# A change to a kernel

A Trainium2 kernel in raw Bass. Each change is traced through the code before it is run; then its result is given, and at the end why.

## The inputs

From the reference program:

~~~python
D_MODEL = 1024
BATCH = 1
SEQ = 512
DEPTH = 2
DEC_BATCH = 8
DEC_SEQ = 8
PAST_LEN = 4096
PAGE_SIZE = 128
HEAD_DIM = 64
HG_HEADS = 4
HG_DK = 64
HG_DV = 64
ATT_HEADS = 6
GLA_HEADS = 6
GLA_DK = 32
GLA_DV = 64
GLA_GATE_RANK = 16
GLA_TAU = 16.0
MIX_WIDTH = HG_HEADS * HG_DV + ATT_HEADS * HEAD_DIM + GLA_HEADS * GLA_DV
D_FF = 4 * D_MODEL
D_PLE = 256
ROPE_THETA = 500000.0
ROT_FRACTION = 4
DILATED_PATTERNS = ((128, 1), (512, 4), (2048, 16))
MAX_WINDOW = 2048
QUERY_BLOCK = 128
RECUR_CHUNK = 64
EPS = 1e-6
IN_SPLITS = (HG_HEADS * HG_DK, HG_HEADS * HG_DK, HG_HEADS * HG_DV, HG_HEADS * HG_DV,
             ATT_HEADS * HEAD_DIM, ATT_HEADS * HEAD_DIM, ATT_HEADS * HEAD_DIM,
             GLA_HEADS * GLA_DK, GLA_HEADS * GLA_DK, GLA_HEADS * GLA_DV, GLA_GATE_RANK, GLA_HEADS * GLA_DV)
D_IN = sum(IN_SPLITS)
kernel_name = 'hybrid_hgrn2_dilated_gla_decode_step'
_drawn_inputs = setup_inputs
def setup_inputs(seed: int = 0) -> dict:
    key = jax.random.key(seed)
    ks = jax.random.split(key, 24)
    f32 = jnp.float32
    win = min(MAX_WINDOW, PAST_LEN)
    def nrm(k, shape, scale):
        return jax.random.normal(k, shape, f32) * scale
    def gain(k, n):
        return 1.0 + 0.1 * jax.random.normal(k, (DEPTH, n), f32)
    return {
        'x_prompt': nrm(ks[0], (BATCH, SEQ, D_MODEL), 1.0),
        'x_sample': nrm(ks[1], (DEC_BATCH, DEC_SEQ, D_MODEL), 1.0),
        'state_hgrn': nrm(ks[2], (DEPTH, DEC_BATCH, HG_HEADS, HG_DK, HG_DV), 0.5),
        'state_gla': nrm(ks[3], (DEPTH, DEC_BATCH, GLA_HEADS, GLA_DK, GLA_DV), 0.5),
        'cache_k': nrm(ks[4], (DEPTH, DEC_BATCH, win, ATT_HEADS, HEAD_DIM), 1.0),
        'cache_v': nrm(ks[5], (DEPTH, DEC_BATCH, win, ATT_HEADS, HEAD_DIM), 1.0),
        'p_prompt': nrm(ks[6], (DEPTH, BATCH, SEQ, D_PLE), 1.0),
        'p_sample': nrm(ks[7], (DEPTH, DEC_BATCH, DEC_SEQ, D_PLE), 1.0),
        'norm_pre_mix': gain(ks[8], D_MODEL),
        'w_in': nrm(ks[9], (DEPTH, D_MODEL, D_IN), D_MODEL ** -0.5),
        'hgrn_lb': nrm(ks[10], (DEPTH, HG_HEADS * HG_DK), 0.5),
        'hgrn_norm': gain(ks[11], HG_HEADS * HG_DV),
        'attn_norm': gain(ks[12], ATT_HEADS * HEAD_DIM),
        'gla_w_gate2': nrm(ks[13], (DEPTH, GLA_GATE_RANK, GLA_HEADS * GLA_DK), GLA_GATE_RANK ** -0.5),
        'gla_b_gate': nrm(ks[14], (DEPTH, GLA_HEADS * GLA_DK), 0.1),
        'gla_norm': gain(ks[15], GLA_HEADS * GLA_DV),
        'w_out': nrm(ks[16], (DEPTH, MIX_WIDTH, D_MODEL), MIX_WIDTH ** -0.5),
        'norm_post_mix': gain(ks[17], D_MODEL),
        'norm_pre_mlp': gain(ks[18], D_MODEL),
        'w_up': nrm(ks[19], (DEPTH, D_MODEL, D_FF), D_MODEL ** -0.5),
        'w_down': nrm(ks[20], (DEPTH, D_FF, D_MODEL), D_FF ** -0.5),
        'norm_post_mlp': gain(ks[21], D_MODEL),
        'w_ple_gate': nrm(ks[22], (DEPTH, D_MODEL, D_MODEL), D_MODEL ** -0.5),
        'w_ple': nrm(ks[23], (DEPTH, D_PLE, D_MODEL), D_PLE ** -0.5),
    }
def setup_inputs(seed=0):
    import zlib
    import numpy as np
    out = dict(_drawn_inputs(seed))
    spreads = {}
    factors = {}
    for name, (base, spread) in spreads.items():
        noise = np.random.default_rng([zlib.crc32(name.encode()), seed]).standard_normal(out[name].shape)
        drawn = base * np.exp(spread * noise) if base else spread * noise
        out[name] = __import__('jax').numpy.asarray(drawn.astype(out[name].dtype))
    for name, factor in factors.items():
        out[name] = (out[name] * factor).astype(out[name].dtype)
    return out
~~~

## The kernel

This version passes the check below. Parts that the changes do not touch are left out, as marked.

~~~python
import math
from contextlib import ExitStack
import numpy as np
import concourse.bass as bass
from concourse import mybir
from concourse.alu_op_type import AluOpType as ALU
F32 = mybir.dt.float32
F32R = mybir.dt.float32r
U32 = mybir.dt.uint32
ACT = mybir.ActivationFunctionType
AX_X = mybir.AxisListType.X
P = 128
D_MODEL, DEPTH = 1024, 2
SEQ, DEC_BATCH, DEC_SEQ = 512, 8, 8
NEW = DEC_BATCH * DEC_SEQ
T = SEQ + NEW
HALF = T // 2
KT = D_MODEL // P
D_FF = 4 * D_MODEL
FT = D_FF // P
# ... lines 21 to 32 left out
ROWS = 96
# ... lines 34 to 38 left out
R_OUT = R_IN2 + len(IN2)
R_PLE = R_OUT + KT
R_UP = R_PLE + 2
R_GATE = R_UP + 2 * FT
UNITS = R_GATE + KT
CHUNKS = FT // KT
RAW = 4
SPLITS = 3
SPLIT = list(range(R_PLE)) + list(range(R_UP, UNITS))
HEADS = 10
HEAD_AT = [(0, 0, 64), (0, 64, 64), (1, 0, 64), (1, 64, 64)] + \
          [(2, 32 * j, 32) for j in range(4)] + [(3, 0, 32), (3, 32, 32)]
GROUPS = [(0, 2), (1, 3), (4, 8), (5, 9), (6,), (7,)]
SLOT = {h: i for i, h in enumerate([h for g in GROUPS for h in g])}
FIRST_SLOT = [sum(len(g) for g in GROUPS[:i]) for i in range(len(GROUPS))]
LEVELS = [0, 1, 2, 4, 8, 16, 32]
SMALL = [l for l, h in enumerate(LEVELS) if 2 * h <= DEC_SEQ]
# ... lines 56 to 67 stand in the diff
XORDER = [0, 1, 5, 6, 7, 2, 3, 4]
EARLY, AHEAD = 5, 2
def slot_of(r):
    return r % RAW
def former(r):
    return max((q for q in range(r) if slot_of(q) == slot_of(r)), default=None)
def loads(r):
    return sum(slot_of(q) == slot_of(r) for q in range(RAW, r + 1))
# ... lines 76 to 85 left out
C_EPS = C_SCALE + 1
C_END = C_EPS + 1
W_PRE, W_MIX, W_MLP, W_DOWN, W_O = 0, 8, 16, 24, 32
# ... lines 89 to 92 left out
W_END = W_G2 + 2 * P
# ... lines 94 to 145 left out
        self.eng, self.sem, self.n = eng, sem, 0
# ... lines 147 to 154 left out
def build(nc, x_t, consts, params, w_first, p_t, s0_in, w_units, ck, cv,
          y_out, kp_out, kn_out, vp_out, vn_out, ck_out, cv_out, sp_out, ss_out):
    with ExitStack() as ctx:
        def sb(name, cols):
            return ctx.enter_context(nc.sbuf_tensor(name, [P, cols], F32))
        sems = []
        def sem(name):
            sems.append(ctx.enter_context(nc.semaphore(name)))
            return sems[-1]
# ... lines 164 to 172 left out
        par = sb("par", W_END)
        ebl_sb = sb("ebl", 4 * 16)
        small = sb("small", 64)
        H = h_sb[:, :].rearrange("p (k t) -> p k t", k=KT)
        X = x_sb[:, :].rearrange("p (k t) -> p k t", k=KT)
# ... lines 178 to 182 left out
        EPS_C = con[:, C_EPS:C_EPS + 1]
        NMAX, SUM, REC = small[:, 0:4], small[:, 4:8], small[:, 8:12]
        NMAXS, SUMS, RECS = small[:, 12:15], small[:, 15:16], small[:, 16:18]
        LB, OMLB, LBT = small[:, 20:22], small[:, 22:24], small[:, 24:32]
        pair = [ctx.enter_context(nc.psum_tensor(f"pair{i}", [P, 2, 512], F32)) for i in range(4)]
        bank = [pair[i // 2][:, i % 2] for i in range(8)]
        def home(name):
            return pair[2 if name in APART else Q[name] % 2]
# ... lines 191 to 199 left out
        x_hi, x_split, u_sq, u_hi, u_split = (sem(n) for n in ("x_hi", "x_split", "u_sq", "u_hi", "u_split"))
# ... lines 201 to 204 left out
        lin_mm, lin_ev = sem("lin_mm"), sem("lin_ev")
        act_steps, dve_steps, pool_steps = sem("act_steps"), sem("dve_steps"), sem("pool_steps")
        sq_pre, acc_pre, xn_ready, rs_ready = sem("sq_pre"), sem("acc_pre"), sem("xn_ready"), sem("rs_ready")
        acc_ready = sem("acc_ready")
# ... lines 209 to 223 left out
        pt_mm, pt_ev = sem("pt_mm"), sem("pt_ev")
        k_landed, v_landed = [[sem(f"{n}_landed{i}") for i in range(2)] for n in "kv"]
        ss_mm, ss_max, ss_exp, ss_p = sem("ss_mm"), sem("ss_max"), sem("ss_exp"), sem("ss_p")
        sp_mm, sp_ev, so_mm, os_ev, st_mm, so_ev = (sem(n) for n in ("sp_mm", "sp_ev", "so_mm", "os_ev", "st_mm", "so_ev"))
        so_mm_h, so_read, rso_ready, pv_mm, pv_ev = (sem(n) for n in ("so_mm_h", "so_read", "rso_ready", "pv_mm", "pv_ev"))
        sqa, att_ready = sem("sqa"), sem("att_ready")
# ... lines 230 to 235 stand in the diff
        assert last - first + 1 == len(sems)
        def used_up(r):
            if r < R_V:
                return lin_mm, Q[IN1[r]] + 1
            if r < R_IN2:
                return v_used, r - R_V + 1
            if r < R_OUT:
                return lin_mm, Q[IN2[r - R_IN2]] + 1
            if r < R_PLE:
                return lin_mm, Q[f"out{r - R_OUT}"] + 1
            if r < R_UP:
                return side_mm, D[f"ple{4 * (r - R_PLE) + 3}"] + 1
            if r < R_GATE:
                c, j = divmod(r - R_UP, 2 * KT)
                return (lin_mm, Q[f"up{c * KT + j}"] + 1) if j < KT else (side_mm, D[f"down{c}{j - KT}"] + 1)
            return lin_mm, Q[f"gate{r - R_GATE}"] + 1
        def freed(r):
            return (w_split, SPLIT.index(r) + 1) if r in SPLIT else used_up(r)
# ... lines 254 to 270 left out
        with nc.Block() as block:
            @block.sync
            def _(sp):
                sp.dma_start(h_sb[:, :], x_t).then_inc(s_x, 16)
                sp.dma_start(con[:, :], consts).then_inc(s_con, 16)
                sp.dma_start(par[:, :], params[0]).then_inc(s_par0, 16)
# ... lines 277 to 280 left out
            def _(act):
                act.wait_ge(s_x, 16)
                for k in range(KT):
                    nc.scalar.activation(X[:, k], H[:, k], ACT.Square).then_inc(s_sq, 1)
            @block.vector
            def _(dve):
                for k in range(1, KT):
# ... lines 288 to 290 left out
                    nc.vector.tensor_tensor(X[:, 0], X[:, 0], X[:, k], ALU.add).then_inc(s_acc, 1)
        with nc.Fori(0, DEPTH) as layer:
# ... lines 293 to 317 left out
            I_OUT = SPLIT.index(R_OUT)
            I_UP = I_OUT + KT
# ... lines 320 to 324 left out
            with nc.Block() as block:
# ... lines 326 to 349 left out
                XH, XL = (v[:, :].rearrange("p (k t) -> p k t", k=KT) for v in (xnh_sb, xnl_sb))
                SUM_PRE = X[:, 0]
                RS = at(9728, T)
# ... lines 353 to 382 left out
                def _(sp):
# ... lines 384 to 401 left out
                    sp.wait_ge(lin_mm, Q[IN2[-1]] + 1)
# ... lines 403 to 431 left out
                def _(pool):
                    pool.wait_ge(lin_mm, 2)
# ... lines 434 to 436 left out
                    for h in range(HEADS):
                        if h == 0:
                            pool.wait_ge(qi_ready, 1)
                            pool.wait_ge(lin_ev, Q["vs1"] + 1)
# ... lines 441 to 443 left out
                        nc.gpsimd.tensor_tensor(
                            vx, V[0:NEW, TT, v_cols(h):v_cols(h) + 64].rearrange("p (a v) -> p a v", a=1).to_broadcast([NEW, DEC_BATCH, 64]),
                            con[0:NEW, C_BATCH:C_BATCH + DEC_BATCH].rearrange("p (b a) -> p b a", a=1).to_broadcast([NEW, DEC_BATCH, 64]),
                            ALU.mult).then_inc(vx_ready, 1)
# ... lines 448 to 451 left out
                    nc.gpsimd.tensor_tensor(GATES[:, 0:2], GATES[:, 0:2], PT_IN, ALU.mult).then_inc(gate_ready, 1)
                    pool.wait_ge(gate_sig, 2)
                    nc.gpsimd.tensor_tensor(GATES[:, 2:5], GATES[:, 2:5], LV[0][:, 0:3], ALU.mult).then_inc(gate_ready, 1)
# ... lines 455 to 466 left out
                def _(pe):
                    def claim(name):
                        q = Q[name]
                        if q >= 2:
                            pe.wait_ge(lin_ev, q - 1)
                        return pair[q % 2]
                    ps = claim("sum_pre")
# ... lines 474 to 476 left out
                    mm.then_inc(lin_mm, 1)
# ... lines 478 to 487 left out
                    pe.wait_ge(w_split, TOGETHER)
                    for s in range(KT + BEHIND[-1]):
                        if s < KT:
                            pe.wait_ge(x_split, s + 1)
                        for u, lag in enumerate(BEHIND):
                            if 0 <= s - lag < KT:
                                mm = steps(home(IN1[u]), w_hi_part(u), w_lo_part(u), s - lag)
                                if s - lag == KT - 1:
                                    mm.then_inc(lin_mm, 1)
                    for i, name in enumerate(IN1):
                        if i < TOGETHER:
                            continue
                        ps = claim(name)
# ... lines 501 to 504 left out
                        mm.then_inc(lin_mm, 1)
                        if name == "hq0":
                            pe.wait_ge(s_par0, 16)
                            pe.wait_ge(lin_ev, Q["gq1"] + 1)
                            for z in range(2):
                                ps = claim(f"z{z}")
# ... lines 511 to 513 left out
                                mm.then_inc(lin_mm, 1)
                    for g in range(2):
                        ps = claim(f"vs{g}")
                        for j in range(4):
                            i = R_V + 4 * g + j
                            pe.wait_ge(w_split, i + 1)
                            for tt in (TT, 0, 1, 2, 3):
# ... lines 521 to 530 left out
                                if tt == TT and j == 3:
                                    mm.then_inc(lin_mm, 1)
                            mm.then_inc(v_used, 1)
                    def project(n, lo=0, hi=6 * KT):
# ... lines 535 to 548 left out
                        if hi == 6 * KT:
                            mm.then_inc(lin_mm, 1)
                    def total(name, lhsT, tiles, ready):
                        ps = claim(name)
                        pe.wait_ge(*ready)
                        for half in range(2):
                            for i, t in enumerate(tiles):
                                mm = nc.tensor.matmul(ps[:, half, 0:HALF], lhsT, t[:, half * HALF:(half + 1) * HALF],
                                                      start=i == 0, stop=i == len(tiles) - 1)
                        mm.then_inc(lin_mm, 1)
# ... lines 559 to 644 left out
                    def partners(i):
                        pe.wait_ge(lin_ev, Q[IN2[5 + i]] + 1)
# ... lines 647 to 846 left out
                    pe.wait_ge(w_split, I_OUT + AHEAD)
                    pe.wait_ge(x_split, KT + EARLY)
# ... lines 849 to 857 left out
                def _(act):
                    st = Steps(act, act_steps)
                    A = nc.scalar.activation
                    def two(ap):
                        return ap.rearrange("p (a t) -> p a t", a=2)
                    def evac(name, dst, func=ACT.Copy, **kw):
                        act.wait_ge(lin_mm, Q[name] + 1)
                        A(two(dst), home(name)[:, :, 0:HALF], func, **kw).then_inc(lin_ev, 1)
                    def leading(dst, src, done):
                        return A(dst, src, ACT.Copy).then_inc(done, 1)
                    def split_w(i):
                        if i < RAW:
                            act.wait_ge(s_w0[i], 16)
                        else:
                            act.wait_ge(w_landed[slot_of(i)], 16 * loads(i))
                        if w_former(i) is not None:
                            act.wait_ge(*used_up(w_former(i)))
                        leading(w_hi_part(i), raw(i), w_hi)
# ... lines 876 to 878 left out
                    act.wait_ge(lin_mm, Q["sum_pre"] + 1)
                    A(two(RS), pair[Q["sum_pre"] % 2][:, :, 0:HALF], ACT.Ln, scale=1.0 / D_MODEL, bias=EPS_C).then_inc(lin_ev, 1)
                    act.wait_ge(lin_ev, Q["sum_pre"] + 1)
                    A(RS, RS, ACT.Exp, scale=-0.5).then_inc(rs_ready, 1)
# ... lines 883 to 886 left out
                    A(LBT[:, 2:6], LBT[:, 2:6], ACT.Exp).then_inc(lb_exp, 1)
# ... lines 888 to 890 left out
                    act.wait_ge(lin_ev, Q["hf1"] + 1)
# ... lines 892 to 902 left out
                    act.wait_ge(lin_ev, Q["z1"] + 1)
# ... lines 904 to 906 left out
                    A(LV[1][:, 2:4], LV[1][:, 2:4], ACT.Ln, bias=1.0).then_inc(z_log, 1)
                    act.wait_ge(f_ready, 1)
                    A(LV[0][:, 0:2], LV[0][:, 0:2], ACT.Ln).then_inc(g_ready, 1)
# ... lines 910 to 916 left out
                    A(LV[1], B, ACT.Exp).then_inc(eb_exp, 1)
                    split_w(11)
                    act.wait_ge(kd_diff, 2)
                    A(LV[0], LV[0], ACT.Exp).then_inc(kd_exp, 1)
                    split_w(12)
                    split_w(13)
                    for g in range(2):
                        act.wait_ge(v_used, 4 * (g + 1))
                        A(V[0:NEW, TT, 512 * g:512 * g + 512], pair[Q[f"vs{g}"] % 2][P - NEW:P, 0, :], ACT.Copy).then_inc(lin_ev, 1)
                        for tt in range(TT):
                            A(V[:, tt, 512 * g:512 * g + 512], bank[4 + tt], ACT.Copy).then_inc(v_ev, 1)
# ... lines 928 to 932 left out
                    def rstd(name, dst, scale):
                        act.wait_ge(lin_mm, Q[name] + 1)
                        A(two(dst), pair[Q[name] % 2][:, :, 0:HALF], ACT.Ln, scale=scale, bias=EPS_C).then_inc(lin_ev, 1)
                        act.wait_ge(lin_ev, Q[name] + 1)
                        A(dst, dst, ACT.Exp, scale=-0.5).then_inc(rs_ready, 1)
                    def kd_turned(tt):
                        m = P if tt < TT else NEW
                        act.wait_ge(kdt_mm, tt + 1)
                        A(KDT[0:m, tt], bank[4 + tt % 2][0:m, :], ACT.Copy).then_inc(kdt_ev, 1)
                    def carried(i):
                        act.wait_ge(in_mm, i + 1)
                        A(OI[:, i, CH:SEQ], bank[4 + i % 2][:, CH:SEQ], ACT.Copy)
                        A(OI[:, i, SEQ:T], bank[4 + i % 2][:, 0:NEW], ACT.Copy).then_inc(in_ev, 1)
                    def decays(l):
                        act.wait_ge(lv_diff, l)
                        v = LV[l % 2] if l in SMALL else LV[l % 2][:, :, 0:SEQ]
                        A(v, v, ACT.Exp).then_inc(lv_exp, 1)
# ... lines 950 to 971 left out
                    act.wait_ge(lin_ev, Q[IN2[4]] + 1)
# ... lines 973 to 975 left out
                    def partner(i):
# ... lines 977 to 981 left out
                        A(two(ROTMP[i % 2]), pair[3][:, :, 0:HALF], ACT.Copy).then_inc(rot_ev, 1)
# ... lines 983 to 993 left out
                    act.wait_ge(lin_mm, Q[IN2[-1]] + 1)
                    for i in range(5):
                        act.wait_ge(o_ready, i + 1)
                        A(SQO[i], X[:, xo[i]], ACT.Square).then_inc(sqo, 1)
                    def ln_o(i):
                        act.wait_ge(so_mm_h, i + 1)
                        A(two(SQO[i]), pair[3][:, :, 0:HALF], ACT.Ln, scale=1.0 / 64, bias=EPS_C).then_inc(so_read, 1)
# ... lines 1001 to 1005 left out
                    def p_turned(i):
                        act.wait_ge(pt_mm, i + 1)
                        A(PTP[i % 2][:, 0:width(i)], bank[6][:, 0:width(i)], ACT.Copy).then_inc(pt_ev, 1)
                    def p_out(c):
                        act.wait_ge(pv_mm, c + 1)
                        act.wait_ge(gate_ready, 6)
                        A(SQA[:, c, 0:SEQ], bank[7][:, :], ACT.Square).then_inc(sqa, 1)
                        A(X[:, 2 + c, 0:SEQ], bank[7][:, :], ACT.Copy).then_inc(pv_ev, 1)
# ... lines 1014 to 1017 left out
                    def s_turned(p):
                        act.wait_ge(sp_mm, p + 1)
                        A(PTB[:, 0:KC].rearrange("p (a k) m -> p a (k m)", a=2), pair[1][:, :, 0:5 * ROWS], ACT.Copy)
                        A(PTB[0:NEW, KC], bank[0][0:NEW, 0:ROWS], ACT.Copy).then_inc(sp_ev, 1)
                    def s_outputs(p):
                        act.wait_ge(so_mm, 2 * p + 2)
                        act.wait_ge(ss_p, p + 1)
                        A(OS[p % 2][0:ROWS, :], bank[3][0:ROWS, 0:256], ACT.Copy,
                          scale=RECS[0:ROWS, p % 2:p % 2 + 1]).then_inc(os_ev, 1)
# ... lines 1027 to 1033 left out
                    for u in range(len(COUPLES)):
# ... lines 1035 to 1046 left out
                        for i in range(2 * u, min(2 * u + 2, 5)):
                            A(SQO[i], SQO[i], ACT.Exp, scale=-0.5).then_inc(rso_ready, 1)
# ... lines 1049 to 1065 left out
                    A(SQA[:, :, SEQ:T], X[:, 2:5, SEQ:T], ACT.Square).then_inc(sqa, 1)
# ... lines 1067 to 1071 left out
                def _(dve):
                    st = Steps(dve, dve_steps)
                    tt_, ts_, stt = nc.vector.tensor_tensor, nc.vector.tensor_scalar, nc.vector.scalar_tensor_tensor
                    def remainder(dst, src, hi, done):
                        return tt_(dst, src, hi.bitcast(F32), ALU.subtract).then_inc(done, 1)
                    def split_w(i):
                        dve.wait_ge(w_hi, i + 1)
                        remainder(w_lo_part(i), raw(i), w_hi_part(i), w_split)
# ... lines 1080 to 1082 left out
                    tt_(LBT[:, 4:6], par[:, W_LB + 2:W_LB + 4], LBT[:, 0:2], ALU.subtract).then_inc(lb_exp, 1)
# ... lines 1084 to 1086 left out
                    dve.wait_ge(rs_ready, 1)
                    for k in range(KT + 1):
                        if k < KT:
                            stt(XN[:, k], H[:, k], par[:, W_PRE + k:W_PRE + k + 1], RS, ALU.mult, ALU.mult).then_inc(xn_ready, 1)
                        if k >= 1:
                            dve.wait_ge(x_hi, k)
# ... lines 1093 to 1104 left out
                    for i in range(2):
                        n = st.mark(ts_(f[:, i], f[:, i], OMLB[:, i:i + 1], LB[:, i:i + 1], ALU.mult, ALU.add))
                    st.after(n)
                    ts_(K4[:, 0:2], f, -1.0, 1.0, ALU.mult, ALU.add).then_inc(f_ready, 1)
# ... lines 1109 to 1111 left out
                    st.step(stt(LV[0][:, 2:4], LV[1][:, 0:2], 0.0, LV[1][:, 2:4], ALU.min, ALU.subtract))
                    st.step(ts_(LV[0][:, 2:4], LV[0][:, 2:4], 1.0 / 16, None, ALU.mult))
                    split_w(8)
                    dve.wait_ge(g_ready, 1)
                    for r in range(4):
                        nc.vector.tensor_tensor_scan(B[:, r], RESET, LV[0][:, r], 0.0, ALU.mult, ALU.add).then_inc(b_ready, 1)
                    split_w(9)
                    dve.wait_ge(b_ready, 4)
                    for s in range(2):
                        shape = [P, 4, NC, CH] if s == 0 else [P, 4, DEC_BATCH, DEC_SEQ]
                        tt_(chunks_of(LV[0], s), last_of(B, s).to_broadcast(shape), chunks_of(B, s),
                            ALU.subtract).then_inc(kd_diff, 1)
# ... lines 1124 to 1127 left out
                    n = st.mark(nc.vector.tensor_copy(EBL[:, :, 8:16], LV[1][:, :, SEQ + DEC_SEQ - 1:T:DEC_SEQ]))
                    dve.wait_ge(kd_exp, 1)
                    dve.wait_ge(lin_ev, Q["gk1"] + 1)
                    tt_(LV[0], LV[0], K4, ALU.mult).then_inc(kd_ready, 1)
                    tt_(QI, Q4, LV[1], ALU.mult).then_inc(qi_ready, 1)
                    for i in range(12, 19):
# ... lines 1134 to 1140 stand in the diff
                            st.step(tt_(SC[:, c], SC[:, c - 1],
                                        EBL[:, :, c:c + 1].to_broadcast([P, 4, 64]), ALU.mult))
                        dve.wait_ge(u_mm, c + 1)
                        ins = tt_(SC[:, c], SC[:, c], add, ALU.add) if c > 0 else nc.vector.tensor_copy(SC[:, c], add)
                        ins.then_inc(u_ev, 1)
                        dve.wait_ge(u_ev, c + 1)
# ... lines 1147 to 1150 left out
                    for r in range(4):
# ... lines 1152 to 1154 left out
                        st.step(tt_(s, s, EBL[0:n, r, 8:16].rearrange("p (b a) -> p b a", a=1).to_broadcast([n, DEC_BATCH, 64]), ALU.mult))
                        dve.wait_ge(us_mm, [2, 4, 8, 10][r])
                        tt_(s, s, bank[6 + r % 2][0:n, :].rearrange("p (b v) -> p b v", v=64), ALU.add).then_inc(us_ev, 1)
                    def diff(l):
# ... lines 1159 to 1163 left out
                        st.mark(tt_(d0, mid, b0, ALU.subtract))
                        tt_(d1, b1, mid, ALU.subtract).then_inc(lv_diff, 1)
                    def scale(l):
# ... lines 1167 to 1169 left out
                        n = st.mark(tt_(d0, d0, blocks(K4, h, 0)[0], ALU.mult))
                        st.after(n)
                        tt_(d1, d1, blocks(Q4, h, 1)[0], ALU.mult).then_inc(lv_ready, 1)
                    def rotate(i):
# ... lines 1174 to 1177 left out
                        tt_(ROTQK[:, i], ROTQK[:, i], ROTMP[i % 2], ALU.add).then_inc(rot_ready, 1)
# ... lines 1179 to 1216 left out
                    for t in range(5):
# ... lines 1218 to 1223 left out
                        tt_(x[:, SEQ:T], OI[:, t, SEQ:T], bank[4 + 2 * (t % 2)][:, 4 * CH:5 * CH], ALU.add).then_inc(o_ready, 1)
                    def o_norm(i):
# ... lines 1226 to 1228 left out
                        tt_(x, x, GATES[:, i], ALU.mult).then_inc(gate_ready, 1)
# ... lines 1230 to 1239 left out
                    def p_norm(i):
# ... lines 1241 to 1243 left out
                        ts_(sm, sm, REC[:, i % 4:i % 4 + 1], None, ALU.mult).then_inc(ps_p, 1)
# ... lines 1245 to 1275 left out
                    for u in range(len(COUPLES)):
# ... lines 1277 to 1291 left out
                        if 8 <= u < 11:
                            for n in range(2 * (u - 8), min(2 * (u - 7), EARLY)):
                                k = XORDER[n]
                                dve.wait_ge(x_hi, KT + n + 1)
                                remainder(OL[:, XLPLACE[k]], X[:, k], OH[:, XPLACE[k]], x_split)
                        if 9 <= u < 9 + AHEAD:
                            dve.wait_ge(w_hi, I_OUT + u - 8)
                            remainder(w_ahead(wal_sb, u - 9), raw(R_OUT + u - 9), w_ahead(wah_sb, u - 9), w_split)
                    s_out(PAIRS - 1)
                    rstd("sum_att")
                    for i in range(3):
                        stt(X[:, 2 + i], X[:, 2 + i], par[:, W_O + 2 + i:W_O + 3 + i], RSA, ALU.mult, ALU.mult).then_inc(att_ready, 1)
                    for n in range(EARLY, KT):
                        k = XORDER[n]
                        dve.wait_ge(x_hi, KT + n + 1)
                        remainder(OL[:, XLPLACE[k]], X[:, k], OH[:, XPLACE[k]], x_split)
# ... lines 1308 to 1310 left out
            y_sb = later("y", 4608, KT * T, F32)
            uh_sb, ul_sb = later("u_hi_part", 9216, KT * T), later("u_lo_part", 13824, KT * T)
            wh_sb, wl_sb = later("w_hi_part", 18432, SPLITS * 1024), later("w_lo_part", 21504, SPLITS * 1024)
            tmp_sb = later("tmp", 24576, 6 * T, F32)
            with nc.Block() as block:
                XH, XL, UH, UL, Y = (tiles(v) for v in (xh_sb, xl_sb, uh_sb, ul_sb, y_sb))
# ... lines 1317 to 1323 stand in the diff
                def w_part(sb_, i):
                    return sb_[:, (i % SPLITS) * 1024:(i % SPLITS + 1) * 1024]
                @block.sync
                def _(sp):
                    for r in range(R_OUT + RAW, UNITS):
                        if r == R_OUT + RAW + 3:
                            sp.wait_ge(lin_mm, Q[f"out{AHEAD - 1}"] + 1)
# ... lines 1331 to 1334 left out
                    sp.dma_start(par[:, :], params[bass.ds(layer + 1, 1)].rearrange("l p n -> (l p) n")).then_inc(s_par, 16)
# ... lines 1336 to 1343 left out
                def _(pool):
                    for b in range(2, DEC_BATCH):
                        pool.wait_ge(lin_mm, Q[f"up{5 * (b - 2)}"] + 1)
                        copy_cache(pool, b)
                @block.tensor
                def _(pe):
                    def split_product(ps, i, xh, xl, done, ready=None, order=range(KT)):
                        pe.wait_ge(w_split, i + 1)
                        wh, wl = w_part(wh_sb, i), w_part(wl_sb, i)
                        for n, k in enumerate(order):
                            if ready is not None:
                                pe.wait_ge(ready[0], ready[1] + n + 1)
                            cols = slice(k * P, (k + 1) * P)
                            for half in range(2):
                                out, t = ps[:, half, 0:HALF], slice(half * HALF, (half + 1) * HALF)
# ... lines 1359 to 1362 left out
                    def claim(name):
                        q = Q[name]
                        pe.wait_ge(lin_ev, q - 1)
                        return pair[q % 2]
                    def claim_side(name):
                        q = D[name]
# ... lines 1369 to 1377 stand in the diff
                                k = s - lag
                                if not 0 <= k < KT:
                                    continue
                                wh, wl, cols = w_part(wh_sb, i), w_part(wl_sb, i), slice(k * P, (k + 1) * P)
                                for half in range(2):
                                    out, t = home(name)[:, half, 0:HALF], slice(half * HALF, (half + 1) * HALF)
                                    nc.tensor.matmul(out, wh[:, cols], XH[:, k, t], start=k == 0, stop=False)
                                    nc.tensor.matmul(out, wh[:, cols], XL[:, k, t], start=False, stop=False)
                                    mm = nc.tensor.matmul(out, wl[:, cols], XH[:, k, t], start=False, stop=k == KT - 1)
# ... lines 1387 to 1398 stand in the diff
                            pe.wait_ge(x_split, KT + n + 1)
                            k = XORDER[n]
                            cols = slice(k * P, (k + 1) * P)
                            for half in range(2):
                                out, t = home(f"out{u}")[:, half, 0:HALF], slice(half * HALF, (half + 1) * HALF)
                                nc.tensor.matmul(out, wh[:, cols], OH[:, XPLACE[k], t], start=False, stop=False)
                                nc.tensor.matmul(out, wh[:, cols], OL[:, XLPLACE[k], t], start=False, stop=False)
                                mm = nc.tensor.matmul(out, wl[:, cols], OH[:, XPLACE[k], t], start=False, stop=n == KT - 1)
                        mm.then_inc(lin_mm, 1)
                    for j in range(AHEAD, KT):
                        ps = claim(f"out{j}")
                        pe.wait_ge(w_split, I_OUT + j + 1)
                        wh, wl = w_part(wh_sb, I_OUT + j), w_part(wl_sb, I_OUT + j)
                        for n, k in enumerate(XORDER):
                            cols = slice(k * P, (k + 1) * P)
                            for half in range(2):
                                out, t = ps[:, half, 0:HALF], slice(half * HALF, (half + 1) * HALF)
# ... lines 1416 to 1418 left out
                        mm.then_inc(lin_mm, 1)
                    def ple(n):
# ... lines 1421 to 1423 left out
                        ps = claim_side(f"ple{n}")
                        for half in range(2):
                            for k in range(2):
                                o = (2 * (n % 4) + k) * P
                                mm = nc.tensor.matmul(ps[:, half, 0:HALF], raw(r)[:, o:o + P],
                                                      PT_IN[:, k, half * HALF:(half + 1) * HALF], start=k == 0, stop=k == 1)
                        mm.then_inc(side_mm, 1)
                    pe.wait_ge(s_pt, 16)
                    ple(0)
                    ple(1)
# ... lines 1434 to 1448 stand in the diff
                    total("sum_down", 3)
                    claim("gate0")
                    claim("gate1")
                    pe.wait_ge(side_ev, len(SIDE))
                    together([(f"gate{k}", I_GATE + k) for k in range(TOGETHER)], 3 * KT)
                    for k in range(TOGETHER, KT):
                        split_product(claim(f"gate{k}"), I_GATE + k, XH, XL, lin_mm)
                @block.scalar
                def _(act):
                    A = nc.scalar.activation
                    def two(ap):
                        return ap.rearrange("p (a t) -> p a t", a=2)
                    def leading(dst, src, done):
                        return A(dst, src, ACT.Copy).then_inc(done, 1)
                    def split_w(i):
                        if i < len(SPLIT):
                            r = SPLIT[i]
                            act.wait_ge(w_landed[slot_of(r)], 16 * loads(r))
                            if i >= I_OUT + AHEAD + SPLITS:
                                act.wait_ge(*used_up(SPLIT[i - SPLITS]))
                            leading(w_part(wh_sb, i), raw(r), w_hi)
                    def rstd(name):
                        act.wait_ge(lin_mm, Q[name] + 1)
# ... lines 1472 to 1477 stand in the diff
                        A(two(ACC if k == 0 else TMP[k % 2]), src, ACT.Square).then_inc(done, 1)
                    nc.scalar.preload_act_table_set("natural_log_exp_and_others")
                    split_w(I_OUT + AHEAD)
                    for k in range(KT):
                        name = f"out{k}"
                        act.wait_ge(lin_mm, Q[name] + 1)
# ... lines 1484 to 1491 stand in the diff
                    act.wait_ge(x_split, 2 * KT)
                    ple(0)
                    ple(1)
                    rstd("sum_mix")
                    for k in range(KT):
# ... lines 1497 to 1515 stand in the diff
                        for n in range(KT):
                            i, q = I_UP + 2 * KT * c + KT + n, D[f"down{c}{n}"]
                            if c == 0:
                                act.wait_ge(side_mm, q + 1)
                                A(two(Y[:, n]), pair[2 + q % 2][:, :, 0:HALF], ACT.Copy).then_inc(side_ev, 1)
                            split_w(i + SPLITS)
                            if c == CHUNKS - 1:
                                act.wait_ge(side_ev, q + 1)
                                if n == 0:
                                    act.wait_ge(u_split, FT)
                                square(n, two(Y[:, n]), sq_down, acc_down)
                    rstd("sum_down")
                    for k in range(KT):
                        act.wait_ge(h_down, k + 1)
                        leading(XH[:, k], H[:, k], x_hi)
                    def square_new(k):
# ... lines 1532 to 1534 left out
                        A(X[:, 0] if k == 0 else SQN[k % 2], H[:, k], ACT.Square).then_inc(sq_pre, 1)
                    for k in range(KT):
# ... lines 1537 to 1539 left out
                        act.wait_ge(lin_mm, Q[name] + 1)
                        A(two(TMP[k % 2]), home(name)[:, :, 0:HALF], ACT.Sigmoid).then_inc(lin_ev, 1)
                        split_w(I_GATE + k + SPLITS)
# ... lines 1543 to 1546 left out
                def _(dve):
                    st = Steps(dve, dve_steps_b)
                    tt_, stt = nc.vector.tensor_tensor, nc.vector.scalar_tensor_tensor
                    def remainder(dst, src, hi, done):
                        return tt_(dst, src, hi.bitcast(F32), ALU.subtract).then_inc(done, 1)
                    def split_w(i):
                        if i < len(SPLIT):
# ... lines 1554 to 1560 stand in the diff
                            dve.wait_ge(done, k - 1)
                        ins = tt_(ACC, ACC, TMP[k % 2], ALU.add)
                        ins.then_inc(acc_ready if k == KT - 1 else done, 1)
                    def two(ap):
                        return ap.rearrange("p (a t) -> p a t", a=2)
                    split_w(I_OUT + AHEAD)
# ... lines 1567 to 1574 stand in the diff
                    def add_residual(k, n, ready):
# ... lines 1576 to 1606 stand in the diff
                        for n in range(KT):
                            i, q = I_UP + 2 * KT * c + KT + n, D[f"down{c}{n}"]
                            if c > 0:
                                dve.wait_ge(side_ev, D[f"down{c - 1}{n}"] + 1)
                                dve.wait_ge(side_mm, q + 1)
                                tt_(two(Y[:, n]), two(Y[:, n]), pair[2 + q % 2][:, :, 0:HALF], ALU.add).then_inc(side_ev, 1)
                            split_w(i + SPLITS)
                            if c == CHUNKS - 1 and n >= 2:
                                accumulate(n - 1, sq_down, acc_down)
                    accumulate(KT - 1, sq_down, acc_down)
                    rstd("sum_down")
                    for k in range(KT + 2):
# ... lines 1619 to 1622 left out
                        if k >= 2:
                            dve.wait_ge(x_hi, 3 * KT + k - 1)
                            remainder(XL[:, k - 2], H[:, k - 2], XH[:, k - 2], x_split)
                    def add_square(k):
# ... lines 1627 to 1629 left out
                        tt_(X[:, 0], X[:, 0], SQN[k % 2], ALU.add).then_inc(acc_pre, 1)
                    for k in range(KT):
                        split_w(I_GATE + k + SPLITS)
                        dve.wait_ge(lin_ev, Q[f"gate{k}"] + 1)
                        if k == 0:
                            dve.wait_ge(x_split, 4 * KT)
                        st.step(tt_(TMP[k % 2], TMP[k % 2], PL[k], ALU.mult))
                        tt_(H[:, k], H[:, k], TMP[k % 2], ALU.add).then_inc(z_used, 1)
# ... lines 1638 to 1650 left out
def kernel(**inputs):
# ... lines 1652 to 1660 left out
    def units(w):
# ... lines 1662 to 1664 left out
    par = np.zeros((DEPTH + 1, P, W_END), f)
    s0 = np.zeros((DEPTH, P, DEC_BATCH, 4, 64), f)
    cols = dict(zip(IN_NAMES, np.split(np.arange(sum(IN_SPLITS)), np.cumsum(IN_SPLITS)[:-1])))
    for l in range(DEPTH):
# ... lines 1669 to 1693 left out
        up, down = units(a["w_up"][l]), units(a["w_down"][l]).reshape(KT, CHUNKS, P, 1024)
# ... lines 1695 to 1767 left out
~~~

## The check

Each version is built for the chip and then run in the instruction-level simulator with its race detector on. The run must end, and the outputs must be finite and agree with the reference within bounds. A version can fail by a data race, a semaphore race, a deadlock, NaN or inf, wrong values, a read of memory that it has not written, or a refusal by the build. The simulator fills memory that was never written with NaN and refuses most reads of bytes that still belong to an earlier tile.

## Change 1, to the kernel above

~~~diff
--- before.py
+++ after.py
@@ -56,12 +56,13 @@
 LIN = (["sum_pre", "hf0", "hf1", "gq1", "hq0", "z0", "z1", "hq1", "gq0", "gk0", "gk1"]
        + ["vs0", "vs1"]
        + IN2 + ["sum_att"]
-       + [f"out{n}" for n in range(KT)] + ["sum_mix", "sum_mlp"] + [f"up{n}" for n in range(FT)]
+       + [f"out{n}" for n in range(KT)] + ["sum_mix"] + [f"up{n}" for n in range(FT)]
        + ["sum_down"] + [f"gate{n}" for n in range(KT)])
 Q = {name: i for i, name in enumerate(LIN)}
 assert len(Q) == len(LIN)
 SIDE = [f"ple{n}" for n in range(KT)] + [f"down{c}{n}" for c in range(CHUNKS) for n in range(KT)]
 D = {name: i for i, name in enumerate(SIDE)}
+NORMS = ["sum_pre", "sum_att", "sum_mix", "sum_mlp", "sum_down"]
 TOGETHER = 3
 BEHIND = (0, 1, 3)
 APART = ("gq1", "out1", "up2", "gate2")
@@ -230,6 +231,7 @@
         h_saved, h_back = sem("h_saved"), sem("h_back")
         rot_mm, rot_ev = sem("rot_mm"), sem("rot_ev")
         sq_mix, sq_h, h_mix = sem("sq_mix"), sem("sq_h"), sem("h_mix")
+        mlp_mm, mlp_read = sem("mlp_mm"), sem("mlp_read")
         acc_mix, acc_h, xm_ready = sem("acc_mix"), sem("acc_h"), sem("xm_ready")
         sq_down, acc_down, h_down, z_used = sem("sq_down"), sem("acc_down"), sem("h_down"), sem("z_used")
         first, last = min(s.num for s in sems), max(s.num for s in sems)
@@ -1134,7 +1136,7 @@
                         split_w(i)
                     st = Steps(dve, dve_steps_m)
                     def rstd(name):
-                        dve.wait_ge(rs_ready, [n for n in LIN if n.startswith("sum")].index(name) + 1)
+                        dve.wait_ge(rs_ready, NORMS.index(name) + 1)
                     for c in range(NC):
                         add = bank[4 + c % 4][:, 0:256].rearrange("p (r v) -> p r v", r=4)
                         if c > 0:
@@ -1317,7 +1319,6 @@
                 tmp = tmp_sb[:, :].rearrange("p (k t) -> p k t", k=6)
                 TMP, ACC, RS = [tmp[:, 0], tmp[:, 1]], tmp[:, 2], tmp[:, 3]
                 SQN = [ACC, RS]
-                XT = [X[:, 0], X[:, 1]]
                 PL = [X[:, 2 + k] for k in range(6)] + [tmp[:, 4], tmp[:, 5]]
                 def raw(r):
                     return raw_sb[:, slot_of(r) * 1024:(slot_of(r) + 1) * 1024]
@@ -1369,9 +1370,11 @@
                         if q >= 2:
                             pe.wait_ge(side_ev, q - 1)
                         return pair[2 + q % 2]
-                    def together(units, ready):
+                    def together(units, ready, then=None):
                         pe.wait_ge(w_split, units[-1][1] + 1)
                         for s in range(KT + BEHIND[-1]):
+                            if s == KT and then is not None:
+                                then()
                             if s < KT:
                                 pe.wait_ge(x_split, ready + s + 1)
                             for (name, i), lag in zip(units, BEHIND):
@@ -1387,12 +1390,12 @@
                                 if k == KT - 1:
                                     mm.then_inc(lin_mm, 1)
                     def total(name, ready):
-                        ps = claim(name)
+                        ps = pair[3] if name == "sum_mlp" else claim(name)
                         pe.wait_ge(acc_ready, ready)
                         for half in range(2):
                             mm = nc.tensor.matmul(ps[:, half, 0:HALF], ONES, ACC[:, half * HALF:(half + 1) * HALF],
                                                   start=True, stop=True)
-                        mm.then_inc(lin_mm, 1)
+                        mm.then_inc(mlp_mm if name == "sum_mlp" else lin_mm, 1)
                     for u in range(AHEAD):
                         wh, wl = w_ahead(wah_sb, u), w_ahead(wal_sb, u)
                         for n in range(EARLY, KT):
@@ -1434,15 +1437,16 @@
                     total("sum_mix", 1)
                     for n in range(2, KT):
                         ple(n)
-                    total("sum_mlp", 2)
                     claim("up0")
                     claim("up1")
                     pe.wait_ge(side_ev, KT)
-                    together([(f"up{j}", I_UP + j) for j in range(TOGETHER)], 2 * KT)
+                    together([(f"up{j}", I_UP + j) for j in range(TOGETHER)], 2 * KT, lambda: total("sum_mlp", 2))
                     for c in range(CHUNKS):
                         i = I_UP + 2 * KT * c
                         for j in range(TOGETHER if c == 0 else 0, KT):
                             split_product(claim(f"up{c * KT + j}"), i + j, XH, XL, lin_mm)
+                        if c == 0:
+                            pe.wait_ge(mlp_read, 1)
                         for n in range(KT):
                             split_product(claim_side(f"down{c}{n}"), i + KT + n, UH, UL, side_mm,
                                           (u_split, c * KT) if n == 0 else None)
@@ -1472,6 +1476,11 @@
                         A(two(RS), pair[Q[name] % 2][:, :, 0:HALF], ACT.Ln, scale=1.0 / D_MODEL, bias=EPS_C).then_inc(lin_ev, 1)
                         act.wait_ge(lin_ev, Q[name] + 1)
                         A(RS, RS, ACT.Exp, scale=-0.5).then_inc(rs_ready, 1)
+                    def rstd_mlp():
+                        act.wait_ge(mlp_mm, 1)
+                        A(two(RS), pair[3][:, :, 0:HALF], ACT.Ln, scale=1.0 / D_MODEL, bias=EPS_C).then_inc(mlp_read, 1)
+                        act.wait_ge(mlp_read, 1)
+                        A(RS, RS, ACT.Exp, scale=-0.5).then_inc(rs_ready, 1)
                     def square(k, src, done, used):
                         if k >= 3:
                             act.wait_ge(used, k - 2)
@@ -1484,8 +1493,7 @@
                         ps = home(name)[:, :, 0:HALF]
                         square(k, ps, sq_mix, acc_mix)
                         A(two(Y[:, k]), ps, ACT.Copy).then_inc(lin_ev, 1)
-                        if k < KT - 1:
-                            split_w(I_OUT + k + SPLITS)
+                        split_w(I_OUT + k + SPLITS)
                     def ple(n):
                         act.wait_ge(side_mm, n + 1)
                         A(two(PL[n]), pair[2 + n % 2][:, :, 0:HALF], ACT.Copy).then_inc(side_ev, 1)
@@ -1497,19 +1505,14 @@
                         if k + 2 < KT:
                             ple(k + 2)
                         act.wait_ge(h_mix, k + 1)
-                        square(k, two(H[:, k]), sq_h, acc_h)
-                    split_w(I_OUT + KT - 1 + SPLITS)
-                    rstd("sum_mlp")
-                    for k in range(KT):
-                        act.wait_ge(xm_ready, k + 1)
-                        leading(XH[:, k], XT[k % 2], x_hi)
+                        A(XH[:, k], H[:, k], ACT.Copy, scale=par[:, W_MLP + k:W_MLP + k + 1]).then_inc(x_hi, 1)
+                        A(Y[:, k], H[:, k], ACT.Square).then_inc(sq_h, 1)
+                    rstd_mlp()
                     for c in range(CHUNKS):
                         for j in range(KT):
                             g, i = c * KT + j, I_UP + 2 * KT * c + j
-                            if g >= 2:
-                                act.wait_ge(u_split, g - 1)
-                            act.wait_ge(lin_mm, Q[f"up{g}"] + 1)
-                            A(two(TMP[g % 2]), home(f"up{g}")[:, :, 0:HALF], ACT.Relu).then_inc(lin_ev, 1)
+                            act.wait_ge(lin_ev, Q[f"up{g}"] + 1)
+                            A(TMP[g % 2], TMP[g % 2], ACT.Square).then_inc(u_sq, 1)
                             split_w(i + SPLITS)
                             act.wait_ge(u_sq, g + 1)
                             leading(UH[:, j], TMP[g % 2], u_hi)
@@ -1554,7 +1557,7 @@
                             dve.wait_ge(w_hi, i + 1)
                             remainder(w_part(wl_sb, i), raw(SPLIT[i]), w_part(wh_sb, i), w_split)
                     def rstd(name):
-                        dve.wait_ge(rs_ready, [n for n in LIN if n.startswith("sum")].index(name) + 1)
+                        dve.wait_ge(rs_ready, NORMS.index(name) + 1)
                     def accumulate(k, squared, done):
                         dve.wait_ge(squared, k + 1)
                         if k >= 2:
@@ -1567,8 +1570,7 @@
                     for k in range(KT):
                         if k >= 1:
                             accumulate(k, sq_mix, acc_mix)
-                        if k < KT - 1:
-                            split_w(I_OUT + k + SPLITS)
+                        split_w(I_OUT + k + SPLITS)
                     rstd("sum_mix")
                     def normed(k, w):
                         return stt(Y[:, k], Y[:, k], par[:, w + k:w + k + 1], RS, ALU.mult, ALU.mult).then_inc(y_normed, 1)
@@ -1576,31 +1578,29 @@
                         dve.wait_ge(y_normed, n + 1)
                         tt_(H[:, k], H[:, k], Y[:, k], ALU.add).then_inc(ready, 1)
                     dve.wait_ge(h_back, 16)
-                    for k in range(KT + 2):
+                    for k in range(KT + 3):
                         if k < KT:
                             normed(k, W_MIX)
                         if 1 <= k <= KT:
                             add_residual(k - 1, k - 1, h_mix)
+                        if 2 <= k <= KT + 1:
+                            j = k - 2
+                            dve.wait_ge(x_hi, 2 * KT + j + 1)
+                            stt(XL[:, j], H[:, j], par[:, W_MLP + j:W_MLP + j + 1], XH[:, j].bitcast(F32),
+                                ALU.mult, ALU.subtract).then_inc(x_split, 1)
                         if k >= 4:
-                            accumulate(k - 3, sq_h, acc_h)
-                    accumulate(KT - 1, sq_h, acc_h)
-                    split_w(I_OUT + KT - 1 + SPLITS)
+                            j = k - 3
+                            dve.wait_ge(sq_h, j + 1)
+                            if j >= 2:
+                                dve.wait_ge(acc_h, j - 1)
+                            tt_(ACC, Y[:, 0] if j == 1 else ACC, Y[:, j], ALU.add).then_inc(acc_ready if j == KT - 1 else acc_h, 1)
                     rstd("sum_mlp")
-                    dve.wait_ge(h_mix, KT)
-                    for k in range(KT + 1):
-                        if k < KT:
-                            if k >= 2:
-                                dve.wait_ge(x_split, 2 * KT + k - 1)
-                            stt(XT[k % 2], H[:, k], par[:, W_MLP + k:W_MLP + k + 1], RS, ALU.mult, ALU.mult).then_inc(xm_ready, 1)
-                        if k >= 1:
-                            dve.wait_ge(x_hi, 2 * KT + k)
-                            remainder(XL[:, k - 1], XT[(k - 1) % 2], XH[:, k - 1], x_split)
                     for c in range(CHUNKS):
                         for j in range(KT):
                             g, i = c * KT + j, I_UP + 2 * KT * c + j
                             t = TMP[g % 2]
-                            dve.wait_ge(lin_ev, Q[f"up{g}"] + 1)
-                            tt_(t, t, t, ALU.mult).then_inc(u_sq, 1)
+                            dve.wait_ge(lin_mm, Q[f"up{g}"] + 1)
+                            stt(two(t), home(f"up{g}")[:, :, 0:HALF], 0.0, two(RS), ALU.max, ALU.mult).then_inc(lin_ev, 1)
                             split_w(i + SPLITS)
                             dve.wait_ge(u_hi, g + 1)
                             remainder(UL[:, j], t, UH[:, j], u_split)
~~~

### Trace

1. Hunks in order.
   - `LIN` loses `sum_mlp`, so `Q` of `up*`, `sum_down` and `gate*` drops by one. `NORMS` is new.
   - Semaphores `mlp_mm` and `mlp_read` are added.
   - Both DVE `rstd` helpers index `NORMS`.
   - `XT` (X tiles 0 and 1) is removed.
   - `together` gains `then`, called at `s == KT`.
   - `total("sum_mlp")` uses `pair[3]` and `mlp_mm`.
   - PE takes that total inside the `up` group, then waits on `mlp_read` before `down0*`.
   - ACT gains `rstd_mlp`.
   - In the out loop of ACT and DVE, `split_w(I_OUT + k + SPLITS)` loses its guard `k < KT - 1`.
   - ACT writes `XH` from `H` scaled by `par`, and squares into `Y`. DVE writes `XL` from `H`, and `ACC` from `Y`.
   - Relu moves to DVE, which reads PSUM into `TMP` and applies the factor `RS` there. The Square moves to ACT.

2. `NORMS`: the order is pre, att, mix, mlp, down, so `rstd("sum_mlp")` waits for `rs_ready` 4 and `sum_down` for 5. ACT's `rstd_mlp` still increments `rs_ready` once, between mix and down. The counts agree.

3. Do the shifted `Q` numbers break the ping-pong? `up0` is now Q[sum_mix]+1. `claim("up0")` waits for `lin_ev` = q-1, which covers out7, the last user of that pair. `claim("up1")` waits for the value that covers `sum_mix`. `up2` is in `APART`, so it stands in `pair[2]`, guarded by `pe.wait_ge(side_ev, KT)`. Later, `up3` waits until up1 has been read, and `up4` until up2 has. The pairs stay distinct.

4. `sum_mlp` in `pair[3]`: the earlier tenants are the odd `ple` tiles, up to ple7, whose reads are counted in `side_ev` 8, waited on before `together`. The next tenant is down01, after `pe.wait_ge(mlp_read, 1)`. The call at s = 8 falls between open groups, but those use other banks, so by the Trainium skill's page on PSUM a first matmul there clears no bits of theirs. This place holds.

5. `ACC` and `Y`: for j = 1, DVE waits for `sq_h` 2 and writes Y0 + Y1. For j = 2 it waits for `acc_h` 1, and for j = 7 for `acc_h` 6 and then increments `acc_ready` to 2. ACT squares into `Y[:, k]` after `h_mix` k+1, which DVE raises only once its residual add has read `Y[:, k]`. Ordered.

6. `XH`/`XL`: `x_hi` runs from 17 to 24, and the DVE waits `2 * KT + j + 1` are 17 to 24. `x_split` follows with the same range, which `together(..., 2 * KT)` expects. The `[P, 1]` scale with Copy is a legal operand of ACTIVATE. Where `xh_sb` lies against the `ple` operands is set in left-out lines.

7. The moved Relu: `stt(two(t), home(...), 0.0, two(RS), ALU.max, ALU.mult)` has one PSUM input and one SBUF input, which the PSUM page of the Trainium skill allows for VectorE. Since `RS` is one positive number per token, relu(up)·rs squared matches the former value. `TMP[g % 2]`: before trip g, DVE has already waited for `u_hi` g-1 in trip g-2, so ACT has read the tile. `lin_ev` now gets increments from DVE for `up*`; `sum_mix` precedes them through `rs_ready`, and `sum_down` follows every one. No confusion of increments.

8. The removed guard. Is the weight for k = 7 available that early? The last trip calls `split_w(I_OUT + 7 + 3)` = `split_w(I_UP + 2)`, as `I_UP = I_OUT + KT`. `SPLIT` skips the two ple units, so entry `I_UP + 2` is r = `R_UP + 2`.

9. ACT then executes `act.wait_ge(w_landed[slot_of(r)], 16 * loads(r))`. With `RAW = 4` and `slot_of(r) = r % RAW`, the former tenant of that slot is R_UP + 2 - 4 = R_UP - 2 = `R_PLE`, since `R_UP = R_PLE + 2`. For k = 6 the unit is R_UP + 1 and the former tenant is R_PLE - 1, the last out weight, freed by its own split. So k = 7 is the first trip whose slot belongs to a ple unit.

10. When is `R_PLE` free? It is not in `SPLIT`, so `freed` gives `used_up`: `side_mm, D[f"ple{4 * (r - R_PLE) + 3}"] + 1` = `side_mm` 4, which means ple0 to ple3 have all been multiplied. The sync engine's wait lines in its load loop are left out, but `former` and `freed` state the contract, and the load cannot land earlier without overwriting weights that `ple` reads through `raw(r)`.

11. Can PE reach ple3 by then? PE issues `ple(0)` and `ple(1)`, then `total("sum_mix", 1)`, then `ple(2)`. `claim_side("ple2")` executes `pe.wait_ge(side_ev, q - 1)` = 1, and ple3 needs 2. Those increments come only from ACT's `ple(0)` and `ple(1)`, whose copies increment `side_ev`.

12. Where are these on ACT? After the out loop: `act.wait_ge(x_split, 2 * KT)`, `ple(0)`, `ple(1)`, `rstd("sum_mix")`. ACT's queue is strict FIFO, and it stands at the `w_landed` wait of trip 7 before them. So ACT waits for the load of R_UP + 2, the load waits for `side_mm` 4, PE waits for `side_ev` 1, and that increment is behind ACT's wait. The circle is closed.

13. Does another engine break the circle? DVE's own trip 7 calls `split_w(I_UP + 2)`, which waits for `w_hi` from the same blocked ACT, ahead of `rstd("sum_mix")`. Nobody else increments `side_ev` at this stage; DVE does so only for `down` with c > 0. In the version before, the call followed the loop holding `ple(k + 2)`, after every ple copy, so this wait could be met.

14. Forecast: the arithmetic and the new PSUM placement hold where printed. The early split of R_UP + 2 stops on a raw slot still owned by the ple weights, in the first layer and on every schedule. Were the hidden sync wait missing, the overwrite would be a race instead, but `freed` makes that unlikely. A hang is expected.

Verdict before the run: it deadlocks (chance of passing: 4 in 100).

### Result

The version deadlocked.

~~~text
DeadlockException: Deadlock detected!
simulate(): machine quiescent with 38 timeline(s) still parked — deadlock:
  Core 0: ACT waits for SP, SP waits for PE, PE waits for ACT.
  The program has branches, so an instruction said to be still to come may never run.
  Core 0: ACT is stuck at I-9374 (EventSemaphore, just before kernel.py:1466): w_landed3 (Sem118) is 128 and must be >= 144. SP I-167 (DMACopy, kernel.py:383) adds 16 on each pa
~~~

## Trying a fix

Steps 8 to 13 found this: `w_landed3` at 128 but needing 144 gives `loads(r)` 9, slot 3, so r = 39. Its slot's former unit is 35, `R_PLE`, freed at `side_mm` 4, behind ACT's own `ple` copies. Trip 7 must split after them, on both ACT and DVE.

~~~diff
--- before.py
+++ after.py
@@ -1494,5 +1494,6 @@
                         square(k, ps, sq_mix, acc_mix)
                         A(two(Y[:, k]), ps, ACT.Copy).then_inc(lin_ev, 1)
-                        split_w(I_OUT + k + SPLITS)
+                        if k < KT - 1:
+                            split_w(I_OUT + k + SPLITS)
                     def ple(n):
                         act.wait_ge(side_mm, n + 1)
@@ -1508,4 +1509,5 @@
                         A(XH[:, k], H[:, k], ACT.Copy, scale=par[:, W_MLP + k:W_MLP + k + 1]).then_inc(x_hi, 1)
                         A(Y[:, k], H[:, k], ACT.Square).then_inc(sq_h, 1)
+                    split_w(I_OUT + KT - 1 + SPLITS)
                     rstd_mlp()
                     for c in range(CHUNKS):
@@ -1571,5 +1573,6 @@
                         if k >= 1:
                             accumulate(k, sq_mix, acc_mix)
-                        split_w(I_OUT + k + SPLITS)
+                        if k < KT - 1:
+                            split_w(I_OUT + k + SPLITS)
                     rstd("sum_mix")
                     def normed(k, w):
@@ -1595,4 +1598,5 @@
                                 dve.wait_ge(acc_h, j - 1)
                             tt_(ACC, Y[:, 0] if j == 1 else ACC, Y[:, j], ALU.add).then_inc(acc_ready if j == KT - 1 else acc_h, 1)
+                    split_w(I_OUT + KT - 1 + SPLITS)
                     rstd("sum_mlp")
                     for c in range(CHUNKS):
~~~

ACT issues every `ple` copy before it waits for unit 39, so `side_mm` can reach 4 and the load can land. Both splits precede the waits for the `sum_mlp` result, which PE forms only after `together` has seen that `w_split` count, so no new circle arises. The main remaining risk is that `XH` and `XL`, now written while `ple` products still run, share bytes with operands placed in left-out lines. Chance of passing: 83 in 100.

The patched version passed the check.

The run confirms that both splits placed after the `ple` copies cure the hang, in the simulator and not on a chip. It does not show that the loop's end is the needed place, and the patch orders more than the fault asks. `together` waits for that split before its first product, so the `up` group now starts after all of ACT's squares and DVE's adds into `ACC`. That gives up their overlap. Of ACT's copies only `ple(0)` and `ple(1)` have to come first, since ple3 waits for `side_ev` 2. With ACT's split right after `ple(1)`, DVE's split could stay at trip 7, where its part of `sum_mix` is already added (not run). So the words "on both ACT and DVE" before the patch ask for more than the fault does. The ACT and DVE hunks were not tested apart.

## Why change 1 failed

The rule comes from the code and the message: a wait must not precede, on the same queue, the work that its increment depends on. Before the change the guard `if k < KT - 1:` and the later call, behind the loop with `ple(k + 2)`, kept that order. With ACT's split behind its loop, as in the patch, DVE left at trip 7 would wait for `w_hi` before the adds that raise `h_mix`, for which that loop waits (not run). A chip would hang too: the Trainium skill's page on debugging hangs lists unsatisfiable semaphore waits, and its PSUM page calls ScalarE's queue strict FIFO.

The trace in hindsight. Steps 8 to 12 decided it and hold. Step 10 inferred SP's wait from `freed`, since the load loop is left out; the message's "SP waits for PE" bears it out and settles the hedge in step 14 about a race instead. Step 6 left the placement of `xh_sb` open; the patched version keeps the same `XH` writes and passed in the simulator.

To carry over. When a weight split is moved earlier on an in-order queue, find the former tenant of its raw slot, who frees it, and check that no increment needed for that freeing stands later on the same queue, on each engine that makes the matching split.
